# A change to a kernel

A Trainium2 kernel in raw Bass. Each change is traced through the code before it is run; then its result is given, and at the end why.

## The inputs

From the reference program:

~~~python
D_MODEL = 1024
BATCH = 1
SEQ = 256
DEPTH = 1
HEAD_DIM = 64
BRANCH_WIDTH = D_MODEL // 2
N_BRANCHES = 4
N_HEADS = BRANCH_WIDTH // HEAD_DIM
SSM_HEADS = N_HEADS
SSM_GROUPS = 2
SSM_STATE = 128
SSM_CONV = 4
SSM_CHUNK = 256
SSM_BC = SSM_GROUPS * SSM_STATE
SSM_CONV_DIM = BRANCH_WIDTH + 2 * SSM_BC
MOBA_BLOCK = 256
MOBA_TOPK = 3
MOBA_Q_CHUNK = 64
FOX_Q_BLOCK = 128
SWA_WINDOW = 128
SWA_KV_HEADS = 2
REL_BUCKETS = 32
REL_MAX_EXACT = REL_BUCKETS // 2
REL_MAX_DISTANCE = 1024
N_BIAS_HEADS = 2 * N_HEADS
D_FF = 256 * math.ceil(8 * D_MODEL / 3 / 256)
NORM_EPS = 1e-6
SPLIT_SIZES = (
    BRANCH_WIDTH,
    SSM_CONV_DIM,
    SSM_HEADS,
    3 * BRANCH_WIDTH,
    3 * BRANCH_WIDTH,
    N_HEADS,
    BRANCH_WIDTH,
    2 * SWA_KV_HEADS * HEAD_DIM,
    N_BRANCHES * D_MODEL,
)
D_IN_PROJ = sum(SPLIT_SIZES)
SPLIT_POINTS = [int(v) for v in np.cumsum(SPLIT_SIZES)[:-1]]
CHUNK = 64
Q_BLOCK = 128
N_MIX_HEADS = D_MODEL // HEAD_DIM
RWKV_DECAY_LORA = 64
def setup_inputs(seed=0):
    out = dict(first_inputs(seed))
    for name, value in second_inputs(seed + 1).items():
        if name != "x":
            out[name + "_2"] = value
    return out
def setup_inputs(seed=0):
    import zlib
    import numpy as np
    out = dict(_drawn_inputs(seed))
    spreads = {}
    factors = {'conv_b': 3.3,
     'sinks': 2.795,
     'rwkv_w2_2': 6.622,
     'rwkv_a0_2': 4.159,
     'rwkv_k_k_2': 118.866,
     'rwkv_k_a_2': 3.15,
     'rwkv_gn_g_2': 15.496,
     'rwkv_gn_b_2': 39.949,
     'mla_q_norm_g_2': 8.0,
     'mla_kv_norm_g_2': 8.0,
     'mla_q_qk_g_2': 8.0,
     'mla_k_qk_g_2': 8.0,
     'gdn_o_norm_g_2': 13.124,
     'ln_ffn_g_2': 3.564,
     'rwkv_r_k_2': 4.069}
    for name, (base, spread) in spreads.items():
        noise = np.random.default_rng([zlib.crc32(name.encode()), seed]).standard_normal(out[name].shape)
        drawn = base * np.exp(spread * noise) if base else spread * noise
        out[name] = jnp.asarray(drawn.astype(out[name].dtype))
    for name, factor in factors.items():
        out[name] = (out[name] * factor).astype(out[name].dtype)
    return out
~~~

## The kernel

This version passes the check below. Parts that the changes do not touch are left out, as marked.

~~~python
from contextlib import ExitStack
import concourse.bass as bass
from concourse import mybir
F32 = mybir.dt.float32
F32R = mybir.dt.float32r
I32 = mybir.dt.int32
ALU = mybir.AluOpType
ACT = mybir.ActivationFunctionType
AX_X = mybir.AxisListType.X
P = 128
S = 256
TT = S // P
# ... lines 13 to 27 left out
CHUNKS = [("in1", i, w) for i, w in enumerate([KD * 384] + [KD * 512] * 10)]
# ... lines 29 to 36 left out
CHUNKS += [("down2", i, 4 * D) for i in range(FF2_KT // 4)]
# ... lines 38 to 53 left out
SPLIT = ("in1", "branch", "out1", "ffn1", "down1", "out2", "ffn2", "down2")
PIECE = 2048
PIECES = [(n, i, j) for n, i, w in CHUNKS if n in SPLIT or (n == "in2" and i < SPLIT_IN2)
          for j in range(-(-w // PIECE))]
_first = PIECES.index(("out2", 0, 0))
PIECES[_first:_first + 4] = [("out2", i, j) for j in range(2) for i in range(2)]
PIECE_AT = {p: k for k, p in enumerate(PIECES)}
GATE_PIECE = 2 * 512
GATE_PIECES = [(i, j) for i in range(8) for j in range(4)]
# ... lines 63 to 87 left out
def weight_slots(kind, index):
    k = CHUNK_AT[kind, index]
    return k % NRING, k // NRING + 1
SEVEN = (2, 4, 6, 8, 10, 12)
TOKEN_CHUNKS = [("in1", 5), ("in1", 9), ("in1", 10), ("out1", 0), ("out1", 1), ("out2", 0), ("out2", 1)]
def pieces_before(kind, index, j, counted):
    return sum(1 for p in PIECES[:PIECE_AT[kind, index, j] + 1] if p[0] in counted)
# ... lines 95 to 140 left out
FILLS += norm_fills(3) + [(("down2", b), 4 + b) for b in range(4)]
# ... lines 142 to 147 left out
def build(nc, x, weights, params, params2, consts, tables, rel_bias, norm_final, positions, table_dram, out):
    with ExitStack() as ctx:
# ... lines 150 to 152 left out
        def sem(name):
            if name not in sems:
                sems[name] = ctx.enter_context(nc.semaphore(name))
            return sems[name]
# ... lines 157 to 163 left out
        HN = placed("HN", [P, TT, D])
        HT = placed("HT", [P, KD, S])
# ... lines 166 to 169 left out
        RING_LOW = [over(f"RING_LOW{i}", f"weights{i}", 0, [SLOT]) for i in range(NRING)]
        BIAS = placed("BIAS", [P, 16, S])
        ARENA = placed("ARENA", [P, 26112])
# ... lines 173 to 185 left out
        OVER_HN, OVER_HT = OVER_BOTH[:, 0, :, :], OVER_BOTH[:, 1, :, :]
        MIX_LOW = over("MIX_LOW", "ARENA", 17408, [KD, S])
        FIRST_HIGH, FIRST_LOW = over("FIRST_HIGH", "BIAS", 0, [KD, S]), over("FIRST_LOW", "BIAS", KD * S, [KD, S])
# ... lines 189 to 197 left out
        OWN_PARTS = {("down1", 5, 0): (over("DOWN1_HIGH", "HT", 0, [PIECE]), over("DOWN1_LOW", "ARENA", 22016, [PIECE])),
                     ("down2", 7, 1): (over("DOWN2_HIGH", "HT", 0, [PIECE]), over("DOWN2_LOW", "HN", 0, [PIECE])),
# ... lines 200 to 271 left out
        UM, VD = {"rw": UMR, "gd": UMG}, {"rw": VDR, "gd": VDG}
# ... lines 273 to 298 left out
        HID_SUMS = [(over(f"HID_SUMS_HIGH{n}", place, at, [4, P]), over(f"HID_SUMS_LOW{n}", place, at + 512, [4, P]))
                    for n, (place, at) in enumerate([("BIAS", 1024 * i) for i in range(4)] + [("NF", 0), ("SM8", 0)])]
        W_SUMS = [(over("W_SUMS_HIGH0", "HT", 0, [4, 512]), over("W_SUMS_LOW0", "HN", 0, [4, 512])),
                  (over("W_SUMS_HIGH1", "ARENA", 8192, [4, 512]), over("W_SUMS_LOW1", "ARENA", 16384, [4, 512]))]
        W_SUMS_AT = [0, 0, 1, 0, 1, 0]
        def raw(place, at, n, w):
            return place[:, at:at + n * w].rearrange("p (a b) -> p a b", a=n)
        BIAS_ROWS, HN_ROWS = [t[:, :, :].rearrange("p a b -> p (a b)") for t in (BIAS, HN)]
        HID_RAW = [raw(BIAS_ROWS, 1024 * i + 512, 4, P) for i in range(4)] + [raw(NF, 512, 4, P), raw(SM8, 512, 4, P)]
        W_RAW = [raw(HN_ROWS, 0, 4, 512), raw(ARENA, 16384, 4, 512)]
# ... lines 309 to 333 left out
        def piece_parts(k):
            kind, i, _ = PIECES[k]
            rows = 4 if (kind, i) in TOKEN_CHUNKS else {"branch": 4, "down1": 2, "down2": 2}.get(kind, KD)
            if kind == "out2":
                return [t[:, :].rearrange("p (k n) -> p k n", k=rows) for t in OUT2_PARTS[k - PIECE_AT["out2", 0, 0]]]
            b = {"in1": 1, "ffn2": 1, "down2": 1, "in2": 2}.get(kind, 0)
            n = PIECE if PIECES[k] in FIRST_HIDDEN else rows * piece_source(k).shape[-1]
            if PIECES[k] in OWN_PARTS:
                return [t[:, 0:n].rearrange("p (k n) -> p k n", k=rows) for t in OWN_PARTS[PIECES[k]]]
            return [t[b][k % 2][:, 0:n].rearrange("p (k n) -> p k n", k=rows) for t in (W_HIGH, W_LOW)]
        def piece_source(k):
            kind, i, j = PIECES[k]
            width = CHUNKS[CHUNK_AT[kind, i]][2]
            rows = {"branch": 4, "down1": width // D, "down2": width // D}.get(kind, KD)
            w = rings[weight_slots(kind, i)[0]][:, 0:width].rearrange("p (k n) -> p k n", k=rows)
            if kind in ("down1", "down2"):
                return w[:, 2 * j:2 * j + 2, :]
            if (kind, i) in TOKEN_CHUNKS:
                return w[:, 4 * j:4 * j + 4, :]
            if PIECES[k] in FIRST_HIDDEN:
                return w[:, :, :].rearrange("p k (t j n) -> p k j t n", t=2, j=2)[:, :, j, :, :]
            n = 512 if kind == "branch" else 256
            return w[:, :, j * n:min((j + 1) * n, width // rows)]
        def seven(k):
            kind, i, j = PIECES[k]
            return SEVEN.index(2 * i + j) if kind == "down2" and 2 * i + j in SEVEN else None
        def part_of(t, k):
            if seven(k) is None:
                return t
            return t.rearrange("p k n -> p (k n)")[:, 0:1536]
        def wait_sums_place(eng, n):
            if n == 0:
                eng.wait_ge(sem("jobs_written"), len(JOBS))
            elif n == W_SUMS_AT.index(1):
                eng.wait_ge(sem("down2_pieces_read"), 4)
            else:
                last = max(m for m in range(n) if W_SUMS_AT[m] == W_SUMS_AT[n])
                eng.wait_ge(sem("down2_pieces_read"), SEVEN[last] + 1)
        FIRST_HIDDEN = [(kind, 0, j) for kind in ("ffn1", "ffn2") for j in range(2)]
        def like_source(part, k):
            return part.rearrange("p k (t n) -> p k t n", t=2) if PIECES[k] in FIRST_HIDDEN else part
        CONV_SPLITS = {2: 5, 4: 6, 5: 7, 7: 8}
        def wait_piece_used(eng, k):
            kind, i, j = PIECES[k]
# ... lines 378 to 387 left out
            elif PIECES[k + 1:k + 2] and PIECES[k + 1][0] == kind:
# ... lines 389 to 391 left out
        def gate_parts(p):
            i, j = GATE_PIECES[p]
            slot = weight_slots("gate", i)[0]
            cut = slice(j * GATE_PIECE, (j + 1) * GATE_PIECE)
            low = RING_LOW[slot][:, cut].rearrange("p (k n) -> p k n", k=2)
            return GATE_HIGH[p % 2][:, :, :], low, rings[slot][:, cut].rearrange("p (k n) -> p k n", k=2)
# ... lines 398 to 415 left out
        def _(sp):
            for k, (kind, i, width) in enumerate(CHUNKS):
                if k >= NRING:
# ... lines 419 to 421 left out
                    elif (was, n, 0) in PIECE_AT:
                        sp.wait_ge(sem("pieces_split"), max(PIECE_AT[p] for p in PIECES if p[:2] == (was, n)) + 1)
# ... lines 424 to 444 left out
                sp.dma_start(rings[k % NRING][:, 0:width], src).then_inc(sem(f"weights_in{k % NRING}"), 16)
            for b in range(3):
                wait_fill_out(sp, ("down2", b))
# ... lines 448 to 450 left out
            for j in range(2):
                if j:
                    wait_fill_out(sp, ("down2", 3))
# ... lines 454 to 480 left out
        def _(pe):
            state = {"fill": 0, "job": 0, "operand": None}
            def wait_operand(k):
                if state["operand"] is not None:
# ... lines 485 to 515 left out
            def chunk(kind, i, k, n):
                slot, turn = weight_slots(kind, i)
                pe.wait_ge(sem(f"weights_in{slot}"), 16 * turn)
                return rings[slot][:, 0:k * n].rearrange("p (k n) -> p k n", k=k)
# ... lines 520 to 549 left out
            def split_piece(kind, i, j):
                k = PIECE_AT[kind, i, j]
# ... lines 552 to 561 left out
            def f_job_split(kind, i, j, high, low):
                w = split_piece(kind, i, j)
                o = open_job((kind, i, j))
                for t in range(2):
                    ins = product3(o[:, t * S:(t + 1) * S],
                                   [[part[:, k, t * P:(t + 1) * P] for k in range(KD)] for part in w],
                                   [[part[:, k, :] for k in range(KD)] for part in (high, low)])
                close_job(ins)
            def f_jobs_split(kind, i, high=OVER_HT, low=OVER_HN):
                for j in range(2):
                    f_job_split(kind, i, j, high, low)
# ... lines 573 to 589 left out
            def wide_tile(o, w, t, ks):
                for k in ks:
                    wait_operand(k)
                    high, low = [part[:, k, t * P:(t + 1) * P] for part in w]
                    pe.matmul(o[:, :].rearrange("p (q n) -> p q n", q=2), high, OVER_BOTH[:, :, k, :], start=(k == 0), stop=False,
                              skip_group_check=True)
                    ins = pe.matmul(o[:, 0:S], low, OVER_HT[:, k, :], start=False, stop=(k == KD - 1), skip_group_check=True)
# ... lines 597 to 621 left out
            def t_half(kind, i, j, high, low, ready=None, between=None):
                w = split_piece(kind, i, j)
                for tt in range(TT):
# ... lines 625 to 629 left out
                    for n in range(4):
# ... lines 631 to 633 left out
                        ins = product3(o[:, :], [[part[:, k, tt * P:(tt + 1) * P]] for part in (high, low)],
# ... lines 635 to 641 left out
            def t_jobs_split(kind, i, high, low):
                for j in range(2):
                    t_half(kind, i, j, high, low)
# ... lines 645 to 876 left out
            def seven_products(c, high, low):
                n = SEVEN.index(c)
                w, hid, sums = split_piece("down2", c // 2, c % 2), HID_SUMS[n], W_SUMS[W_SUMS_AT[n]]
# ... lines 880 to 882 left out
                def product(o, left, right, own):
                    return product3(o[:, :], [[part] for part in left], [[part] for part in right],
                                    first=own and n == 0, last=own and n == len(SEVEN) - 1)
                def hidden(t, k):
                    return [part[:, 2 * c + 1 - k, t * P:(t + 1) * P] for part in (high, low)]
# ... lines 888 to 893 left out
                for at, o, left in ((0, BK[1], 0), (1, BK[3], 2), (2, BK[2], 1), (3, BK[6], None)):
                    pe.wait_ge(sem("weight_sums_split"), 2 * n + at // 2 + 1)
                    ins = product(o, hidden(1, 1) if left is None else [part[:, left, :] for part in hid],
                                  [part[:, at, :] for part in sums], left is not None)
                return ins
            def down(kind, high, low, nk, ready, fills):
# ... lines 900 to 903 left out
                def part(c, k, b):
                    t, (tt, dc) = 2 * c + k, divmod(b, 2)
                    w = split_piece(kind, c // 2, c % 2)
                    return product3(o[b][:, :], [[part[:, t, tt * P:(tt + 1) * P]] for part in (high, low)],
                                    [[part[:, k, dc * 512:(dc + 1) * 512]] for part in w],
                                    first=(t == 0), last=(t == nk - 1))
                for c in range(nk // 2 - 2):
                    if kind == "down2" and c in SEVEN:
                        ready(2 * c + 1)
                        ins = seven_products(c, high, low)
# ... lines 914 to 1279 left out
            def inverse(fam, part, after=None):
                um, vd, turn = UM[fam], VD[fam], 0 if fam == "rw" else 1
                for lv in range(1, LEVELS - 1):
                    for g in range(3):
                        pe.wait_ge(sem("masked_by_pool"), 15 * turn + 3 * (lv - 1) + g + 1)
                        if lv == 1:
                            pe.wait_ge(sem("inverse_started"), 3 * turn + g + 1)
# ... lines 1287 to 1291 left out
                    for g in range(3):
                        wait_fill_out(pe, (fam, "p", lv, g))
                        if lv > 1:
                            pe.wait_ge(sem("turned_by_dve"), 15 * turn + 3 * (lv - 2) + g + 1)
# ... lines 1296 to 1312 left out
                for g in range(3):
                    wait_fill_out(pe, (fam, "p", LEVELS - 1, g))
                    pe.wait_ge(sem("turned_by_dve"), 15 * turn + 12 + g + 1)
# ... lines 1316 to 1339 left out
            def out2(dc, tt, ks):
                o = job_bank(("out2", dc, tt))
                for k in ks:
                    if k == 0:
                        assert open_job(("out2", dc, tt)) is o
# ... lines 1345 to 1391 left out
            down("down2", HID2_HIGH, HID2_LOW, FF2_KT,
                 lambda t: pe.wait_ge(sem("hidden_split"), FF1_CHUNKS + t // 2 + 1), "down2")
# ... lines 1394 to 1411 left out
        def _(act):
# ... lines 1413 to 1436 left out
                    wait_job_out(act, ("out1" if m == 1 else "out2", dc, tt))
                    junk = JUNK[m][:, 2 * tt + dc, :]
                cols = slice(dc * 512, (dc + 1) * 512)
                act.activation(junk, X[:, tt, cols], ACT.Square, accum_out=HALF_SUMS[:, 0, tt, dc:dc + 1])\
                    .then_inc(sem("half_sums"), 1)
                if m == 2:
                    if n >= 2:
                        act.wait_ge(sem("half_sums"), 4 + n - 1)
                    act.wait_ge(sem("x_gained"), 2 * tt + dc + 1)
                    act.activation(JUNK2[(n + 1) % 3], HN[:, tt, cols], ACT.Square, accum_out=HALF_SUMS[:, 1, tt, dc:dc + 1])\
                        .then_inc(sem("half_sums"), 1)
            def token_root(m, tt):
                n = 2 * TOKEN_NORMS[m] + tt
                act.wait_ge(sem("token_sums"), n + 1)
                if m == 2:
                    act.activation(TWO_SCALES[:, tt, :], TWO_SUMS[:, tt, :], ACT.Sqrt, scale=1.0 / D)\
                        .then_inc(sem("token_roots"), 1)
                else:
                    act.activation(RMS[:, tt:tt + 1], SUMSQ[:, tt:tt + 1], ACT.Sqrt, bias=SMALL[0], scale=1.0 / D)\
                        .then_inc(sem("token_roots"), 1)
            def scale_second(m):
                act.wait_ge(sem("token_scales"), 2 * TOKEN_NORMS[m] + 2)
                src, scale = (HN, TWO_SCALES[:, 1, 1:2]) if m == 2 else (X, RSTD[:, 1:2])
                act.activation(HN[:, 1, 512:D], src[:, 1, 512:D], ACT.Copy, scale=scale).then_inc(sem("hn1_second"), 1)
            def split_high(k):
                if k >= len(PIECES):
                    return
                kind, i, _ = PIECES[k]
                slot, turn = weight_slots(kind, i)
                if PIECES[k] == ("in1", 1, 0):
                    act.wait_ge(sem("second_weights_in"), 16)
                else:
                    act.wait_ge(sem(f"weights_in{slot}"), 16 * turn)
                if PIECES[k] == ("in2", 0, 0):
                    act.wait_ge(sem("hidden_split"), FF1_CHUNKS)
                elif PIECES[k] == ("in2", 0, 1):
                    fill_arrived(act, ("down1", 3))
                elif PIECES[k][0:2] in (("down1", 5), ("down2", 7)):
                    wait_piece_used(act, k - (3 if PIECES[k] in OWN_PARTS else 2))
                elif kind == "ffn2" and PIECES[k] in FIRST_HIDDEN:
                    wait_piece_used(act, PIECE_AT["out2", 1, 0])
                elif PIECES[k] == ("in1", 2, 0):
                    wait_piece_used(act, PIECE_AT["in1", 0, 0])
                elif k >= 2 and kind != "out2" and PIECES[k] != ("in1", 1, 0):
                    wait_piece_used(act, k - 2)
                act.activation(part_of(like_source(piece_parts(k)[0], k), k), part_of(piece_source(k), k), ACT.Copy)\
                    .then_inc(sem("pieces_high"), 1)
                n = seven(k)
                if n is not None:
# ... lines 1486 to 1492 stand in the diff
                gain = [prm("norm_mix", 0, 8), prm("norm_ffn", 0, 8), prm("ln_mix", 0, 8), prm("ln_ffn", 0, 8)][n]
                high = (FIRST_HIGH, OVER_HT, IN2_HIGH, OVER_HT)[n]
                for b in banks:
                    o = fill_arrived(act, ("norm", n, b))
                    for j in range(2):
                        k = 2 * b + j
                        ins = act.activation(high[:, k, :], o[:, j * S:(j + 1) * S], ACT.Copy, scale=gain[:, k:k + 1])
                    ins.then_inc(sem("operand_high"), 1)
            def stage(job, reader):
                o = job_arrived(act, job)
                n = len(stage_readers)
                if n >= 2:
                    act.wait_ge(sem(stage_readers[n - 2][0]), stage_readers[n - 2][1])
                stage_readers.append(reader)
                n = S if job == ("in2", 6, 0) else 2 * S
                act.activation(staged(job)[:, 0:n], o[:, 0:n], ACT.Copy)
                return o
            stage_readers = []
            def gate_high(p):
                if p >= len(GATE_PIECES):
                    return
                slot, turn = weight_slots("gate", GATE_PIECES[p][0])
                act.wait_ge(sem(f"weights_in{slot}"), 16 * turn)
                if p >= 2:
                    wait_gate_piece_used(act, p - 2)
                high, _, src = gate_parts(p)
                act.activation(high, src, ACT.Copy).then_inc(sem("gate_high"), 1)
            def conv_tap(n, release=True):
                job, half, _ = conv_tile(n)
                w, bias = conv_weights(n)
                if n in CONV_SPLITS:
                    split_high(CONV_SPLITS[n])
                o = stage(job, ("conv_sum", min(n + 2, 17))) if half == 0 else job_bank(job)
                if n >= 2:
                    act.wait_ge(sem("conv_done"), n - 1)
                src = o[:, half * S:(half + 1) * S]
                if n < 8:
                    ins = act.activation(ACC[:, n % 2, :], src, ACT.Identity, bias=bias, scale=w[3])
                else:
                    ins = act.activation(ACC[:, n % 2, :], src, ACT.Copy, scale=w[3])
                ins.then_inc(sem("conv_tap"), 1)
                if (half or job == ("in2", 6, 0)) and release:
                    act.wait_ge(sem("conv_tap"), n + 1)
                    act.sem_inc(sem(f"job_out{JOB_AT[job] % 4}"), 1)
            def conv_tanh(n):
                act.wait_ge(sem("conv_sum"), n + 1)
                act.activation(TH[:, n % 2, :], ACC[:, n % 2, :], ACT.Tanh).then_inc(sem("conv_tanh"), 1)
            def convs(first, last):
                for n in range(first, last):
# ... lines 1542 to 1627 left out
            for p in range(NP):
# ... lines 1629 to 1647 left out
                if p == 14:
                    act.wait_ge(sem("heads_done"), 12)
                    split_high(PIECE_AT["branch", 0, 0])
# ... lines 1651 to 1669 left out
            split_high(PIECE_AT["branch", 0, 1])
# ... lines 1671 to 1679 left out
            for i in range(4):
                split_high(PIECE_AT["branch", i, 0] + 2)
                if i == 3:
                    mix_high((0, 1))
                split_high(PIECE_AT["branch", i, 0] + 3)
# ... lines 1685 to 1687 left out
            out1 = PIECE_AT["out1", 0, 0]
# ... lines 1689 to 1705 left out
            for n, (c, j, t) in enumerate(tiles_of(FF1_CHUNKS)):
                cross_out("ffn1", n, (c, j, t))
                if n % 2:
                    split_high(PIECE_AT["ffn1", 0, 0] + n // 2 + 2)
# ... lines 1710 to 1715 left out
            in2 = PIECE_AT["in2", 0, 0]
            warm_root()
            for k in range(PIECE_AT["down1", 0, 0] + 2, in2 + 1):
# ... lines 1719 to 1789 left out
            slot, turn = weight_slots("in2", 3)
            act.wait_ge(sem(f"weights_in{slot}"), 16 * turn)
            rates = rings[slot][:, 0:KD * 396].rearrange("p (k n) -> p k n", k=KD)
# ... lines 1793 to 1864 left out
            def inverse(fam, part, after=None):
                turn = 0 if fam == "rw" else 1
# ... lines 1867 to 1876 left out
                act.wait_ge(sem("turned_by_dve"), 15 * turn + 15)
# ... lines 1878 to 1883 left out
                gate_tanh(turn + 1)
# ... lines 1885 to 1922 left out
            out2 = PIECE_AT["out2", 0, 0]
# ... lines 1924 to 1949 left out
            def hidden2_high(q):
                if q - 1 in SEVEN:
                    hidden_sums_high(SEVEN.index(q - 1))
# ... lines 1953 to 1955 left out
            for n, (c, j, t) in enumerate(tiles_of(FF2_CHUNKS)):
                q = 2 * c + j
                cross_out("ffn2", n, (c, j, t))
                if n % 2:
                    split_high(PIECE_AT["ffn2", 0, 0] + n // 2 + 2)
                if q and t == 0 and c:
                    hidden2_high(q - 1)
                if q == 1 and t:
                    hidden2_high(0)
            hidden2_high(q)
            for k in range(PIECE_AT["down2", 0, 0] + 2, len(PIECES)):
                split_high(k)
            act.wait_ge(sem("hidden_split"), FF1_CHUNKS + FF2_KT // 2)
            act.wait_ge(sem("down2_pieces_read"), SEVEN[-1] + 1)
            act.activation(HF2[:, 0, :], BK[0][:, :], ACT.Copy).then_inc(sem("cross_by_act"), 1)
        @block.vector
        def _(dve):
            steps = [0]
            def link(ins):
                steps[0] += 1
                ins.then_inc(sem("dve_steps"), 1)
                dve.wait_ge(sem("dve_steps"), steps[0])
            def bc(ap, shape):
                return ap.to_broadcast(shape)
            def flat(t):
                return t.rearrange("p a b -> p (a b)")
            def token_scale(m, tt):
                n = 2 * TOKEN_NORMS[m] + tt
                if m == 2:
                    two = TWO_SUMS[:, tt, :]
                    dve.wait_ge(sem("half_sums"), 4 + 4 * tt + 3)
                    link(dve.scalar_tensor_tensor(out=two[:, 0:1], in0=HALF_SUMS[:, 0, tt, 0:1], scalar=D * EPS,
                                                  in1=HALF_SUMS[:, 0, tt, 1:2], op0=ALU.add, op1=ALU.add))
                    link(dve.scalar_tensor_tensor(out=two[:, 1:2], in0=two[:, 0:1], scalar=EPS,
                                                  in1=HALF_SUMS[:, 1, tt, 0:1], op0=ALU.mult, op1=ALU.add))
                    dve.wait_ge(sem("half_sums"), 4 + 4 * (tt + 1))
                    dve.tensor_tensor(two[:, 1:2], two[:, 1:2], HALF_SUMS[:, 1, tt, 1:2], ALU.add)\
                        .then_inc(sem("token_sums"), 1)
                dve.wait_ge(sem("token_roots"), n + 1)
                if m == 2:
                    ins = dve.reciprocal(TWO_SCALES[:, tt, :], TWO_SCALES[:, tt, :])
                    src, scale = HN, TWO_SCALES[:, tt, 1:2]
                else:
                    ins = dve.reciprocal(RSTD[:, tt:tt + 1], RMS[:, tt:tt + 1])
                    src, scale = X, RSTD[:, tt:tt + 1]
                ins.then_inc(sem("token_scales"), 1)
                dve.wait_ge(sem("token_scales"), n + 1)
                n = 512 if tt else D
                dve.tensor_scalar(HN[:, tt, 0:n], src[:, tt, 0:n], scale, None, ALU.mult).then_inc(sem(f"hn{tt}_ready"), 1)
            operand_parts = [0]
            def operand_high_arrived():
                operand_parts[0] += 1
                dve.wait_ge(sem("operand_high"), operand_parts[0])
            def split_low(k):
# ... lines 2010 to 2033 stand in the diff
                        dve.tensor_tensor(flat(low[:, half, :]), flat(sums[:, half, :]), flat(high[:, half, :]).bitcast(F32),
                                          ALU.subtract).then_inc(sem("weight_sums_split"), 1)
            def norm_gains(n, banks=range(4)):
                gain = [prm("norm_mix", 0, 8), prm("norm_ffn", 0, 8), prm("ln_mix", 0, 8), prm("ln_ffn", 0, 8)][n]
                high, low = {0: (FIRST_HIGH, FIRST_LOW), 2: (IN2_HIGH, IN2_LOW)}.get(n, (OVER_HT, OVER_HN))
                for b in banks:
                    operand_high_arrived()
                    o = fill_arrived(dve, ("norm", n, b))
                    for j in range(2):
                        k = 2 * b + j
                        ins = dve.scalar_tensor_tensor(out=low[:, k, :], in0=o[:, j * S:(j + 1) * S],
                                                       scalar=gain[:, k:k + 1], in1=high[:, k, :].bitcast(F32),
                                                       op0=ALU.mult, op1=ALU.subtract)
                        if j:
                            fill_out(ins, ("norm", n, b))
                        else:
                            ins.then_inc(sem("operand_low"), 1)
            def take(job, dst, scale=1.0):
                o = job_arrived(dve, job)
                job_out(dve.tensor_scalar(dst, o[:, :], scale, None, ALU.mult), job)
            def minus_abs(src, t):
                dve.scalar_tensor_tensor(out=t, in0=src, scalar=-1.0, in1=src, op0=ALU.mult, op1=ALU.min)\
                    .then_inc(sem("sp_minus_abs"), 1)
            def softplus(k, src, t, dst):
                if k:
                    minus_abs(src, t)
                dve.wait_ge(sem("sp_exp"), k + 1)
                dve.tensor_scalar(t, t, 1.0, None, ALU.add).then_inc(sem("sp_exp1"), 1)
                dve.wait_ge(sem("sp_ln"), k + 1)
                link(dve.scalar_tensor_tensor(out=dst, in0=src, scalar=0.0, in1=t, op0=ALU.max, op1=ALU.add))
            def conv_taps(n):
                job, half, _ = conv_tile(n)
                w, _ = conv_weights(n)
                if n in CONV_SPLITS:
                    split_low(CONV_SPLITS[n])
                dve.wait_ge(sem("conv_tap"), n + 1)
                o = staged(job)[:, half * S:(half + 1) * S]
                for tap in (2, 1, 0):
                    d = 3 - tap
                    a = ACC[:, n % 2, d:S]
                    ins = dve.scalar_tensor_tensor(out=a, in0=o[:, 0:S - d], scalar=w[tap], in1=a,
                                                   op0=ALU.mult, op1=ALU.add)
                    if tap:
                        link(ins)
                ins.then_inc(sem("conv_sum"), 1)
            def conv_out(n):
                dve.wait_ge(sem("conv_tanh"), n + 1)
                dve.scalar_tensor_tensor(out=conv_tile(n)[2], in0=TH[:, n % 2, :], scalar=1.0, in1=ACC[:, n % 2, :],
# ... lines 2082 to 2097 left out
            (high, low), src = piece_parts(0), piece_source(0)
# ... lines 2099 to 2103 left out
            dve.tensor_tensor(low[:, 4:8, :], src[:, 4:8, :], high[:, 4:8, :].bitcast(F32), ALU.subtract)\
# ... lines 2105 to 2133 left out
            dve.tensor_tensor_scan(FCUM, ones[0:NH, :], SPX[:, S:2 * S], 0.0, ALU.mult, ALU.subtract)\
# ... lines 2135 to 2141 left out
            dve.tensor_tensor(DECAY_PARTS[32:32 + NH, :], rows, DECAY_PARTS[0:NH, :].bitcast(F32), ALU.subtract)\
# ... lines 2143 to 2162 left out
            def gate_low(p):
# ... lines 2164 to 2166 left out
                high, low, src = gate_parts(p)
                dve.tensor_tensor(low, src, high.bitcast(F32), ALU.subtract).then_inc(sem("gate_split"), 1)
# ... lines 2169 to 2241 left out
            for p in range(NP):
# ... lines 2243 to 2257 left out
                if p == 14:
                    split_low(PIECE_AT["branch", 0, 0])
            def y_low(i):
                if i == 0:
                    for b in range(2):
                        o = fill_arrived(dve, ("y_T", 0, b))
                        dve.wait_ge(sem("y_high"), b + 1)
                        for j in range(2):
                            k = 2 * b + j
                            ins = dve.scalar_tensor_tensor(out=YT_LOW[0][:, k, :], in0=o[:, j * S:(j + 1) * S],
                                                           scalar=prm("ssm_norm", k), in1=YT_HIGH[0][:, k, :].bitcast(F32),
                                                           op0=ALU.mult, op1=ALU.subtract)
# ... lines 2270 to 2272 left out
                dve.tensor_tensor(flat(YT_LOW[i % 2]), flat(YB[i]), flat(YT_HIGH[i % 2]).bitcast(F32), ALU.subtract)\
# ... lines 2274 to 2276 left out
            split_low(PIECE_AT["branch", 0, 1])
# ... lines 2278 to 2294 left out
            def mix_low(banks):
                for b in banks:
                    operand_high_arrived()
                    fill_out(dve.tensor_tensor(flat(MIX_LOW[:, 2 * b:2 * b + 2, :]), bank_of(("mix_T", b))[:, :],
                                               flat(OVER_HT[:, 2 * b:2 * b + 2, :]).bitcast(F32), ALU.subtract),
                             ("mix_T", b))
            for i in range(4):
                for j in range(4):
                    if j % 2 and i < 3:
                        split_low(PIECE_AT["branch", i, j // 2] + 2)
# ... lines 2305 to 2307 left out
                    if (i, j) == (3, 1):
                        split_low(PIECE_AT["out1", 0, 0])
# ... lines 2310 to 2313 left out
            split_low(PIECE_AT["out1", 0, 1])
# ... lines 2315 to 2326 left out
            split_low(PIECE_AT["out1", 1, 0])
            for tt in range(TT):
                add_out("out1", 0, tt, 0.5)
            split_low(PIECE_AT["out1", 1, 1])
            split_low(PIECE_AT["ffn1", 0, 0])
# ... lines 2332 to 2335 left out
            split_low(PIECE_AT["ffn1", 0, 1])
# ... lines 2337 to 2341 left out
            def hidden_low(high, low, tiles, src, n):
                dve.wait_ge(sem("hidden_high"), n + 1)
                dve.tensor_tensor(flat(low[:, tiles, :]), src, flat(high[:, tiles, :]).bitcast(F32), ALU.subtract)\
# ... lines 2345 to 2347 left out
            for n, (c, j, t) in enumerate(tiles_of(FF1_CHUNKS)):
# ... lines 2349 to 2366 left out
                if n % 2:
                    split_low(PIECE_AT["ffn1", 0, 0] + n // 2 + 2)
# ... lines 2369 to 2371 left out
            in2 = PIECE_AT["in2", 0, 0]
            for k in range(PIECE_AT["down1", 0, 0] + 2, in2 + 1):
# ... lines 2374 to 2457 left out
            for n, (m, gain) in enumerate(((QM, "q_qk"), (KM, "k_qk"))):
# ... lines 2459 to 2462 left out
                for tt in range(TT):
# ... lines 2464 to 2472 left out
                    dve.tensor_tensor(a, r[0], r[1], ALU.subtract)
# ... lines 2474 to 2492 left out
            link(dve.tensor_tensor(flat(GM).rearrange("p (m w) -> p m w", m=6), g4,
                                   bc(g4[:, :, HD - 1:HD], [P, 6, P]), ALU.subtract))
            dve.tensor_tensor(E3[:, :, :], GM[:, :, :], LW[:, :, :], ALU.subtract).then_inc(sem("decay_sums"), 1)
            dve.wait_ge(sem("rates_high"), 2)
            rates = rings[weight_slots("in2", 3)[0]][:, 0:KD * 396].rearrange("p (k n) -> p k n", k=KD)
            for t in range(2):
                ins = dve.tensor_tensor(RATES_LOW[:, :, 32 * t:32 * t + RH], rates[:, :, 384 + RH * t:384 + RH * (t + 1)],
                                        RATES_HIGH[:, :, 32 * t:32 * t + RH].bitcast(F32), ALU.subtract)
# ... lines 2501 to 2509 left out
            def delta_rule_rows(u):
# ... lines 2511 to 2527 left out
                elif u == NU + 3:
# ... lines 2529 to 2531 left out
                    dve.tensor_tensor(DECAY_PARTS[32:32 + RH, 0:S], GCUM, high.bitcast(F32), ALU.subtract)\
# ... lines 2533 to 2595 left out
            def start_inverse(fam, g):
# ... lines 2597 to 2599 left out
                link(dve.scalar_tensor_tensor(out=um, in0=um, scalar=-1.0, in1=eyes, op0=ALU.mult,
                                              op1=ALU.subtract))
                dve.transpose(flat(tm), flat(um)).then_inc(sem("inverse_started"), 1)
            def update(fam, lv, g):
                tm = flat(TMC[:, 4 * g:4 * g + 4, :])
                o = fill_arrived(dve, (fam, "t", lv, g))
                fill_out(dve.tensor_tensor(tm, tm, o[:, 0:256], ALU.subtract), (fam, "t", lv, g))
            def turn(fam, lv, g):
# ... lines 2608 to 2614 left out
            def inverse(fam, part, after=None):
                for lv in range(1, LEVELS - 1):
# ... lines 2617 to 2619 left out
                    for g in range(3):
                        turn(fam, lv, g)
# ... lines 2622 to 2674 left out
            def subtract_state(name, rhs):
                for par in range(2):
# ... lines 2677 to 2679 left out
                    fill_out(dve.tensor_tensor(r, r, src, ALU.subtract), (name, par))
# ... lines 2681 to 2686 left out
            def delta_between(lv):
# ... lines 2688 to 2708 left out
                elif lv == 4:
# ... lines 2710 to 2715 left out
                    dve.tensor_tensor(Y_MLA_LOW[:, :, :], Y_MLA, OVER_HN[:, 3:5, :].bitcast(F32), ALU.subtract)\
                        .then_inc(sem("y2_split"), 1)
            def delta_after(lv):
# ... lines 2719 to 2728 left out
                elif lv == 5:
                    dve.wait_ge(sem("y2_high"), 2)
                    dve.tensor_tensor(Y_RW_LOW[:, :, :], Y_RW, OVER_HN[:, 0:3, :].bitcast(F32), ALU.subtract)\
# ... lines 2732 to 2747 left out
            split_low(PIECE_AT["out2", 0, 0])
# ... lines 2749 to 2753 left out
            split_low(PIECE_AT["out2", 1, 0])
# ... lines 2755 to 2762 left out
            split_low(PIECE_AT["out2", 0, 1])
# ... lines 2764 to 2769 left out
            for c in range(2):
                dve.wait_ge(sem("y2_high"), 3 + c)
                dve.tensor_tensor(token_half(OVER_HT[:, 5:8, :], c), token_half(Y_GD, c),
                                  token_half(OVER_HN[:, 5:8, :], c).bitcast(F32), ALU.subtract).then_inc(sem("y2_split"), 1)
            wait_piece_used(dve, PIECE_AT["out2", 1, 0])
            split_low(PIECE_AT["out2", 1, 1])
            for tt in range(TT):
                add_out("out2", 0, tt, 1.0)
            split_low(PIECE_AT["ffn2", 0, 0])
            split_low(PIECE_AT["ffn2", 0, 1])
# ... lines 2780 to 2787 left out
            def hidden_sums_low(n):
                high, low = HID_SUMS[n]
                dve.wait_ge(sem("hidden_sums_high"), n + 1)
                dve.tensor_tensor(flat(low), flat(HID_RAW[n]), flat(high).bitcast(F32), ALU.subtract)\
                    .then_inc(sem("hidden_sums_split"), 1)
            def hidden2_low(q):
                if q - 1 in SEVEN:
                    hidden_sums_low(SEVEN.index(q - 1))
                hidden_low(HID2_HIGH, HID2_LOW, slice(2 * q, 2 * q + 2), HF2[:, q % 2, :], FF1_CHUNKS + q)
            for n, (c, j, t) in enumerate(tiles_of(FF2_CHUNKS)):
                q = 2 * c + j
                m = HF2[:, q % 2, :]
                if q >= 2 and t == 0:
                    dve.wait_ge(sem("hidden_split"), FF1_CHUNKS + q - 1)
                    if q - 2 in SEVEN:
                        dve.wait_ge(sem("hidden_sums"), 3 * SEVEN.index(q - 2) + 3)
# ... lines 2804 to 2807 left out
                if n % 2:
                    split_low(PIECE_AT["ffn2", 0, 0] + n // 2 + 2)
# ... lines 2810 to 2814 left out
            for k in range(PIECE_AT["down2", 0, 0] + 2, len(PIECES)):
# ... lines 2816 to 2819 left out
            dve.wait_ge(sem("down2_pieces_read"), SEVEN[-1] + 1)
# ... lines 2821 to 2829 left out
            for b in range(3):
                o = fill_arrived(dve, ("down2", b))
                fill_out(add_to_x(o, b // 2, b % 2, RSTD[:, b // 2:b // 2 + 1]), ("down2", b))
            o = fill_arrived(dve, ("down2", 3))
            for j in range(2):
# ... lines 2835 to 2837 left out
                if j:
                    fill_out(ins, ("down2", 3))
# ... lines 2840 to 2842 left out
        def _(pool):
# ... lines 2844 to 2849 left out
            (high, low), src = piece_parts(0), piece_source(0)
            pool.tensor_tensor(low[:, 0:4, :], src[:, 0:4, :], high[:, 0:4, :].bitcast(F32), ALU.subtract)\
# ... lines 2852 to 2900 left out
            for n, q in enumerate((0, HD)):
                pool.wait_ge(sem("masks_by_pool"), n + 1)
                pool.memset(last[q:q + 32, 32:HD], 1.0).then_inc(sem("masks_by_pool"), 1)
            pool.wait_ge(sem("masks_by_pool"), 3)
            pool.wait_ge(sem("masks_turned"), 1)
            def masks(fam, lv):
                for g in range(3):
                    if lv > 2:
                        fill_arrived(pool, (fam, "p", lv - 2, g))
                    elif fam == "gd":
                        fill_arrived(pool, ("rw", "p", 4, g))
                    pool.tensor_tensor(AIN[lv % 2][:, 4 * g:4 * g + 4, :], STRICT[fam][:, 4 * g:4 * g + 4, 0:HD],
                                       level_mask(lv), ALU.mult).then_inc(sem("masked_by_pool"), 1)
            pool.wait_ge(sem("strict_by_act"), 6)
            for lv in range(1, LEVELS - 1):
                masks("rw", lv)
            for g in range(6):
                wait_fill_out(pool, ("by_b", g))
            pool.tensor_tensor(MB[:, :, :], MB[:, :, :], prm2("incl", 0, P).unsqueeze(1).to_broadcast([P, NM, P]),
                               ALU.mult).then_inc(sem("b_masked"), 1)
            pool.wait_ge(sem("corners_by_act"), 1)
            for lv, first in enumerate((UMG, VDG)):
                pool.tensor_tensor(first[:, :, :], CORNERS[:, :, :], level_mask(lv, NM), ALU.mult)\
                    .then_inc(sem("first_masks_by_pool"), 1)
            pool.wait_ge(sem("first_masks_by_pool"), 2)
            strict = STRICT["gd"]
            for g in range(3):
                fill_arrived(pool, ("rw", "p", 5, g))
                wait_fill_out(pool, ("gkk", 2 * g + 1))
                pool.tensor_tensor(AIN[1][:, 4 * g:4 * g + 4, :], strict[:, 4 * g:4 * g + 4, 0:HD],
                                   VDG[:, 4 * g:4 * g + 4, :], ALU.mult).then_inc(sem("masked_by_pool"), 1)
            pool.wait_ge(sem("masked_by_pool"), 18)
            pool.tensor_tensor(strict[0:HD, :, HD:P], strict[0:HD, :, HD:P], GAT[0:HD, :, HD:P], ALU.mult)\
                .then_inc(sem("decayed_by_pool"), 1)
            pool.wait_ge(sem("decayed_by_pool"), 1)
            for g in range(3):
                pool.wait_ge(sem("inverse_started"), 3 + g + 1)
                at = strict[:, 4 * g:4 * g + 4, 0:HD]
                pool.tensor_tensor(at, at, CORNERS[:, 4 * g:4 * g + 4, :], ALU.mult).then_inc(sem("decayed_by_pool"), 1)
            pool.wait_ge(sem("decayed_by_pool"), 4)
            for lv in range(2, LEVELS - 1):
                masks("gd", lv)
            for n, q in enumerate(SEVEN):
                pool.wait_ge(sem("hidden_ready"), FF1_CHUNKS + q + 1)
                low = HID_RAW[n]
                a = [[HF2[:, q % 2, (1 - k) * S + t * P:(1 - k) * S + (t + 1) * P] for k in range(2)] for t in range(2)]
                pool.tensor_tensor(low[:, 2, :], a[0][0], a[1][0], ALU.subtract)
                pool.tensor_tensor(low[:, 0, :], a[1][0], a[1][1], ALU.add).then_inc(sem("hidden_sums"), 1)
                pool.wait_ge(sem("hidden_sums"), 3 * n + 1)
# ... lines 2950 to 2955 stand in the diff
    from concourse.bass_utils import run_bass_kernel_spmd as run
    a = {k: np.asarray(v) for k, v in inputs.items()}
    f32 = np.float32
    def k_tiles(w):
        return w.reshape(-1, P, w.shape[1]).transpose(1, 0, 2).reshape(-1)
    w = a["w_in"][0]
    splits = dict(zip(("z", "xbc", "dt", "b", "c", "f", "dq", "dkv", "gate"),
                      np.split(w, np.cumsum([512, 1024, 8, 1536, 1536, 8, 512, 256])[0:8], axis=1)))
    dq = splits["dq"].reshape(D, 2, 4, HD).transpose(0, 2, 1, 3).reshape(D, 512)
    bq, bk, bv = np.split(splits["b"], 3, axis=1)
    cq, ck, cv = np.split(splits["c"], 3, axis=1)
    pad = np.zeros((D, 88), w.dtype)
    in1 = [np.concatenate([splits["dkv"], splits["dt"], pad[:, 0:24], splits["f"], pad], axis=1), splits["xbc"][:, 0:512],
           splits["xbc"][:, 512:1024], cq, ck, cv, dq, bq, bk, bv, splits["z"]]
    fg, fu = a["w_ffn_gate"][0], a["w_ffn_up"][0]
    w2 = a["w_in_2"][0]
    r, k, v, zw_za, zg, lat, gd = np.split(w2, np.cumsum([384, 384, 384, 128, 128, 416]), axis=1)
    rw = np.concatenate([zw_za, zg, k, v, r], axis=1)
    in2 = [lat, rw[:, 0:512], rw[:, 512:1024], np.concatenate([rw[:, 1024:], gd[:, 1536:]], axis=1),
           gd[:, 0:512], gd[:, 512:1024], gd[:, 1024:1536]]
    per_chunk = {
        "in1": lambda i: k_tiles(in1[i]),
        "gate": lambda i: k_tiles(splits["gate"][:, i * 512:(i + 1) * 512]),
        "branch": lambda i: k_tiles(a["w_branch"][0, i]),
        "out1": lambda i: k_tiles(a["w_out"][0][:, i * 512:(i + 1) * 512]),
        "ffn1": lambda i: k_tiles(np.concatenate([fg[:, i * 256:(i + 1) * 256], fu[:, i * 256:(i + 1) * 256]], axis=1)),
        "down1": lambda i: k_tiles(a["w_ffn_down"][0][i * 512:(i + 1) * 512]),
        "in2": lambda i: k_tiles(in2[i]),
        "out2": lambda i: k_tiles(a["w_out_2"][0][:, i * 512:(i + 1) * 512]),
        "ffn2": lambda i: k_tiles(a["w_ff1_2"][0][:, i * 512:(i + 1) * 512]),
        "down2": lambda i: k_tiles(a["w_ff2_2"][0][i * 512:(i + 1) * 512]),
    }
    weights = np.concatenate([per_chunk[n](i) for n, i, _ in CHUNKS])
    def cols(v):
        return np.ascontiguousarray(v).reshape(-1, P).T
    def spread(v):
        return np.broadcast_to(np.ascontiguousarray(v).reshape(1, -1), (P, v.size))
    def rows(v, at=0):
        out = np.zeros((P, v.shape[-1] if v.ndim > 1 else 1), v.dtype)
        out[at:at + v.shape[0]] = v.reshape(v.shape[0], -1)
        return out
    p1 = {"norm_mix": cols(a["norm_mix"][0]), "norm_ffn": cols(a["norm_ffn"][0]), "ln_mix": cols(a["ln_mix_g_2"][0]),
          "ln_ffn": cols(a["ln_ffn_g_2"][0]), "conv_w": cols(a["conv_w"][0]), "conv_b": cols(a["conv_b"][0]),
          "ssm_norm": cols(a["ssm_norm_w"][0]), "dt_bias": rows(a["dt_bias"][0]), "a_log": rows(a["a_log"][0]),
          "forget_bias": rows(a["forget_bias"][0], 32), "sinks": spread(a["sinks"][0]), "d_skip": spread(a["d_skip"][0])}
    mu = a["rwkv_mu_2"][0]
    mu = np.concatenate([mu[1152:1408], mu[384:1152], mu[0:384]])
    t, j = np.arange(P)[:, None], np.arange(P)[None, :]
    levels = []
# ... lines 3005 to 3033 left out
    after = np.where(key >= t, 0.0, NEG)
# ... lines 3035 to 3054 left out
~~~

## The check

Each version is built for the chip and then run in the instruction-level simulator with its race detector on. The run must end, and the outputs must be finite and agree with the reference within bounds. A version can fail by a data race, a semaphore race, a deadlock, NaN or inf, wrong values, a read of memory that it has not written, or a refusal by the build. The simulator fills memory that was never written with NaN and refuses most reads of bytes that still belong to an earlier tile.

## Change 1, to the kernel above

~~~diff
--- before.py
+++ after.py
@@ -1486,7 +1486,7 @@
                     high = W_SUMS[W_SUMS_AT[n]][0]
                     wait_sums_place(act, n)
                     for q in range(2):
-                        act.wait_ge(sem("weight_sums"), 2 * n + q + 1)
+                        act.wait_ge(sem("weight_sums"), 3 * n + 2 * q + 1)
                         act.activation(flat(high[:, 2 * q:2 * q + 2, :]), flat(W_RAW[W_SUMS_AT[n]][:, 2 * q:2 * q + 2, :]), ACT.Copy)\
                             .then_inc(sem("weight_sums_high"), 1)
             def norm_gains(n, banks=range(4)):
@@ -2010,24 +2010,13 @@
                 if k >= len(PIECES):
                     return
                 n, src = seven(k), piece_source(k)
-                if n is not None:
-                    slot, turn = weight_slots(*PIECES[k][0:2])
-                    dve.wait_ge(sem(f"weights_in{slot}"), 16 * turn)
-                    wait_sums_place(dve, n)
-                    sums, b = W_RAW[W_SUMS_AT[n]], [[src[:, 1 - j, f * 512:(f + 1) * 512] for f in range(2)] for j in range(2)]
-                    dve.tensor_tensor(sums[:, 1, :], b[1][1], b[0][1], ALU.subtract)
-                    dve.tensor_tensor(sums[:, 0, :], b[0][1], b[0][0], ALU.subtract).then_inc(sem("weight_sums"), 1)
                 dve.wait_ge(sem("pieces_high"), k + 1)
                 high, low = [part_of(like_source(part, k), k) for part in piece_parts(k)]
-                if n is not None:
-                    dve.wait_ge(sem("weight_sums"), 2 * n + 1)
-                    link(dve.tensor_tensor(sums[:, 2, :], b[1][1], sums[:, 0, :], ALU.subtract))
-                    dve.tensor_tensor(sums[:, 3, :], b[1][0], sums[:, 2, :], ALU.subtract).then_inc(sem("weight_sums"), 1)
-                    dve.wait_ge(sem("weight_sums"), 2 * n + 2)
                 dve.tensor_tensor(low, part_of(src, k), high.bitcast(F32), ALU.subtract)\
                     .then_inc(sem("pieces_split"), 1)
                 if n is not None:
-                    high, low = W_SUMS[W_SUMS_AT[n]]
+                    (high, low), sums = W_SUMS[W_SUMS_AT[n]], W_RAW[W_SUMS_AT[n]]
+                    dve.wait_ge(sem("weight_sums"), 3 * n + 3)
                     for q in range(2):
                         dve.wait_ge(sem("weight_sums_high"), 2 * n + q + 1)
                         half = slice(2 * q, 2 * q + 2)
@@ -2950,6 +2939,19 @@
                 pool.tensor_tensor(low[:, 1, :], low[:, 0, :], a[0][0], ALU.subtract).then_inc(sem("hidden_sums"), 1)
                 pool.wait_ge(sem("hidden_sums"), 3 * n + 2)
                 pool.tensor_tensor(low[:, 3, :], a[0][1], low[:, 1, :], ALU.subtract).then_inc(sem("hidden_sums"), 1)
+            for n, c in enumerate(SEVEN):
+                k = PIECE_AT["down2", c // 2, c % 2]
+                src, sums = piece_source(k), W_RAW[W_SUMS_AT[n]]
+                b = [[src[:, 1 - j, f * 512:(f + 1) * 512] for f in range(2)] for j in range(2)]
+                slot, turn = weight_slots(*PIECES[k][0:2])
+                pool.wait_ge(sem(f"weights_in{slot}"), 16 * turn)
+                wait_sums_place(pool, n)
+                pool.tensor_tensor(sums[:, 1, :], b[1][1], b[0][1], ALU.subtract)
+                pool.tensor_tensor(sums[:, 0, :], b[0][1], b[0][0], ALU.subtract).then_inc(sem("weight_sums"), 1)
+                pool.wait_ge(sem("weight_sums"), 3 * n + 1)
+                pool.tensor_tensor(sums[:, 2, :], b[1][1], sums[:, 0, :], ALU.subtract).then_inc(sem("weight_sums"), 1)
+                pool.wait_ge(sem("weight_sums"), 3 * n + 2)
+                pool.tensor_tensor(sums[:, 3, :], b[1][0], sums[:, 2, :], ALU.subtract).then_inc(sem("weight_sums"), 1)
 def kernel(**inputs):
     import numpy as np
     import concourse.bacc as bacc
~~~

### Trace

1. The diff, in order.
 - `split_high` (ScalarE): the wait on `weight_sums` goes from `2 * n + q + 1` to `3 * n + 2 * q + 1`. It guards reads of `W_RAW[W_SUMS_AT[n]]`.
 - `split_low` (VectorE): the four sums are removed, with the waits on `weights_in`, `wait_sums_place(dve, n)` and `weight_sums` 2n+1 and 2n+2, and a `link`. A wait `3 * n + 3` is added after the `pieces_split` increment.
 - GpSimd: a tail loop over `SEVEN` computes the four sums from the ring slot into `W_RAW`, with three increments of `weight_sums` per turn.

2. Arithmetic of the sums. The old rows are row 1 = b11-b01, row 0 = b01-b00, row 2 = b11-row 0, row 3 = b10-row 2. The new lines have the same operands and destinations. For n=0, c=2, so the piece is ("down2", 1, 0) and `piece_source` gives `w[:, 0:2, :]`; for n=5, c=12, chunk 6, j=0. `b` uses the same `src[:, 1 - j, f * 512:(f + 1) * 512]`. The values do not change.

3. Counts. The GpSimd increments come after row 0 (row 1 is issued before it), after row 2 and after row 3, reaching 3n+1, 3n+2, 3n+3. At n=0 ScalarE waits 1 then 3; at n=3, 10 then 12; at n=5, 16 then 18. For q=0 it reads rows 0:2, for q=1 rows 2:4, both finished at those counts. VectorE waits 3, 12, 18. All increments printed for `weight_sums` now come from GpSimd, one queue, each separated from the next by a wait or by program order. No other printed wait uses the semaphore.

4. Does row 1, which carries no increment, reach ScalarE safely? Each Q7 core takes the next instruction only after its own share of the last, and the Trainium skill's GPSIMD page says an instruction completes only when all eight cores are done, with writes landed. Completion of row 0 therefore follows row 1 on every core. Row 2 reads row 0 after `pool.wait_ge(sem("weight_sums"), 3 * n + 1)`, and row 3 reads row 2 after 3n+2. The same-engine read-after-write cases are closed.

5. Does the in-place subtraction overwrite something GpSimd still reads? `W_SUMS_LOW0` lies at HN 0, the bytes of `W_RAW[0]`; `W_SUMS_LOW1` lies at ARENA 16384, the bytes of `W_RAW[1]`. VectorE writes low rows 0:2 over raw rows 0:2, while GpSimd reads raw row 0 to form row 2. VectorE's single wait at 3n+3 comes before the q loop, so rows 2 and 3 are done and both reads are past. ScalarE's read of each half is ordered by `weight_sums_high` 2n+q+1.

6. Is the next turn's raw write ordered after the old contents are used? `W_SUMS_AT` is 0,0,1,0,1,0. n=0 waits `jobs_written` = len(JOBS). n=1 waits `down2_pieces_read` 3, n=2 waits 4, n=3 has last=1 and waits 5, n=4 has last=2 and waits 7, n=5 has last=3 and waits 9. A count of SEVEN[last]+1 means TensorE finished the piece whose products waited on `weight_sums_split`; that follows VectorE's in-place writes, which follow ScalarE's reads. The new writer calls the same function itself, so it does not lean on VectorE's position.

7. What did VectorE's own queue order give the first write into HN that GpSimd lacks? HN last holds `OVER_HN`, the low operand of ffn2. The printed VectorE writers of it, `token_scale` and `norm_gains`, feed TensorE, and the last job follows those reads. For place 1, at n=2, four pieces read frees the old data as it did for the former writer. The exact placement of the hidden tiles is left out; the ordering wait is the same. Some VectorE lines (2804 to 2819) are left out; nothing printed puts an HN access there.

8. The ring slot is the riskiest point. Formerly VectorE finished its sum reads before `pieces_split`; now `pieces_split` for c=2 can rise while GpSimd still reads that slot. Can the sync engine's reload land on it? Its wait is `max(PIECE_AT[p] for p in PIECES if p[:2] == (was, n)) + 1`, which covers both halves of the chunk. For chunk 1 this is the count after c=3. VectorE runs c=2, raises the count, waits `weight_sums` 3, does the sums, and only then runs c=3. So the reload follows GpSimd's third increment, whose four instructions have then read everything. For chunk 4 (c=8, n=3) the count after c=9 follows `weight_sums` 12. The last, chunk 6 at c=12, is followed by c=13 in the same way. The slot stays intact, and the arrival wait `16 * turn` cannot meet a later load early.

9. Waits lost by VectorE. It no longer waits on `weights_in`, but `pieces_high` k+1 is raised by ScalarE after ScalarE waited for that slot. The destination in `W_LOW` is freed by ScalarE's `wait_piece_used` before the same increment. Place safety for the low sums comes through `weight_sums` 3n+3, raised after GpSimd's place wait. The name `sums` is bound in the tuple assignment before the loop uses it; `src` and `high` are bound too.

10. Could the queues lock? GpSimd enters the loop after its hidden sums; those wait `hidden_ready`, up to q=12, during ffn2, whose sides wait only for `hidden_sums`. VectorE reaches c=2 after the ffn2 loop, whose split calls end at n//2+2 = 17, that is c=1. GpSimd n=0 needs jobs and chunk 1 only. n=1 needs three pieces read: c=0, 1, 2, with n=0 sums done. n=2 needs pieces 0 to 3; c=3 needs no sums. n=4 (c=10) needs seven pieces read, c=0 to 6, satisfied by n=0 to 2. n=5 (c=12) needs nine read, c up to 8, satisfied by n=3. Every wait points to earlier pieces; chunk loads point to earlier splits. No cycle forms.

11. Legality and the tail. Operands are SBUF rows of 512, two inputs each, no PSUM, as GpSimd requires; the outputs are written before any read of them. `piece_source`, `weight_slots` and `wait_sums_place` are in scope. ("down2", 7, 1) puts its low part at HN 0, but ScalarE first waits for piece k-3, c=12, to be used, so the n=5 sums are over, and VectorE follows `pieces_high`.

12. Weighing. The riskiest new access is GpSimd's ring read after `pieces_split` no longer covers it; VectorE's wait at 3n+3 before the odd half of the chunk closes it. The counts, places and in-place writes agree. The forecast is that the version passes, with small doubt from the lines left out around HN and the ring.

Verdict before the run: it passes the check (chance of passing: 88 in 100).

### Result

The version passed the check. It also gave the right result on a Trainium2 chip.

## Why change 1 passed

A near version failed with a data race:

~~~text
RaceCondition: Single-core race (core 0)
WRITE(W_SUMS_LOW0_120) without proper synchronization with prior op READ(HN) which is Pool instruction #107, but this WRITE is only synchronized with Pool instructions through #106.
Prior Instruction I-10585 :  PL TensorTensor wait:S[weight_sums]>=1 out=[dt.float32@HN_set+1024:[[2048, 128], [1, 512]]] in=[dt.float32@weights0_set+512:[[4096, 128], [1, 512]], dt.float32@HN_set:[[2048, 128], [1, 512]]] op=AluOpType.subtract  update:S[weight_sums]++1
[cut]
~~~

From that version to this one:

~~~diff
--- before.py
+++ after.py
@@ -2017,4 +2017,5 @@
                 if n is not None:
                     (high, low), sums = W_SUMS[W_SUMS_AT[n]], W_RAW[W_SUMS_AT[n]]
+                    dve.wait_ge(sem("weight_sums"), 3 * n + 3)
                     for q in range(2):
                         dve.wait_ge(sem("weight_sums_high"), 2 * n + q + 1)
~~~

The weakest place is the in-place split. `W_SUMS_LOW0` lies on the HN bytes of `W_RAW[0]`, so VectorE's low write for rows 0:2 overwrites raw row 0, which GpSimd still reads to form `sums[:, 2, :]`.

ScalarE's first half waits only for `weight_sums` 3n+1, so `weight_sums_high` 2n+1 tells VectorE only that rows 1 and 0 are done. The near version lacks `dve.wait_ge(sem("weight_sums"), 3 * n + 3)`. Its message names Pool instruction #107, I-10585: it waits `weight_sums` for 1, writes HN+1024 (row 2) and reads HN+0 (row 0), while the VectorE write is synchronized only through #106. That is turn n=0.

With the wait, both later sums of the turn are complete before either low half is written. For the second half, ScalarE's own wait for 3n+3 gives this already, so the added line matters for q=0.

The rule, from the code and the message: an in-place writer must be ordered after every reader on another engine, not only the reader that signals it. In the kernel before, VectorE made the sums itself and waited `weight_sums` 2n+2 before overwriting them. This version passed in the simulator and gave the right result on the chip.

The trace in hindsight. Step 5 decided it: it asked whether the in-place subtraction overtakes GpSimd's read of row 0 and closed it with the 3n+3 wait, the line the near version lacks.

Step 3 is false in "No other printed wait uses the semaphore": GpSimd also waits on `weight_sums`, for 3n+1 and 3n+2, as step 4 quotes. The counts and places of steps 3, 6, 8 and 10 recount correctly.

Steps 6, 7 and 10 rested partly on left-out lines (where `down2_pieces_read` rises, the hidden tiles, VectorE lines); the pass settles these for the simulator. Step 12 ranked the ring read first; the run shows the raw row was the exposed place.

To carry over. When a producer moves to another engine and its buffer is later overwritten in place, check that the overwriting engine waits for the producer's last read of that buffer, not merely for an intermediate count passed on through a third engine.
